# A change to a kernel

A Trainium2 kernel in raw Bass. Each change is traced through the code before it is run; then its result is given, and at the end why.

## The inputs

From the reference program:

~~~python
D_MODEL = 1024
BATCH = 1
SEQ = 256
DEPTH = 2
N_MIXERS = 2
A_HEADS = 8
A_HEAD_DIM = D_MODEL // A_HEADS
MOBA_BLOCK = 256
MOBA_TOPK = 3
MOBA_QCHUNK = 64
R_HEADS = 4
R_QK_DIM = D_MODEL // R_HEADS
R_V_DIM = 2 * D_MODEL // R_HEADS
R_CHUNK = 128
D_FF = 4 * D_MODEL
ROPE_THETA = 10000.0
EPS = 1e-6
NEG = -1e30
N_A = (DEPTH + 1) // 2
N_R = DEPTH // 2
kernel_name = "moba_retention_hybrid_trunk"
_drawn_inputs = setup_inputs
def setup_inputs(seed: int = 0) -> dict:
    key = jax.random.key(seed)
    ks = jax.random.split(key, 12)
    f32 = jnp.float32
    D = D_MODEL
    return {
        "x": jax.random.normal(ks[0], (BATCH, SEQ, D), f32),
        "norm_mix_g": 1.0 + 0.05 * jax.random.normal(ks[1], (DEPTH, D), f32),
        "norm_mlp_g": 1.0 + 0.05 * jax.random.normal(ks[2], (DEPTH, D), f32),
        "a_w_qkv": jax.random.normal(ks[3], (N_A, D, 3 * D), f32) * D ** -0.5,
        "a_q_gain": 1.0 + 0.05 * jax.random.normal(ks[4], (N_A, A_HEAD_DIM), f32),
        "a_k_gain": 1.0 + 0.05 * jax.random.normal(ks[5], (N_A, A_HEAD_DIM), f32),
        "a_w_o": jax.random.normal(ks[6], (N_A, D, D), f32) * D ** -0.5,
        "r_w_in": jax.random.normal(ks[7], (N_R, D, 6 * D), f32) * D ** -0.5,
        "r_w_out": jax.random.normal(ks[8], (N_R, 2 * D, D), f32) * (2 * D) ** -0.5,
        "mlp_w1": jax.random.normal(ks[9], (DEPTH, D, D_FF), f32) * D ** -0.5,
        "mlp_w2": jax.random.normal(ks[10], (DEPTH, D_FF, D), f32) * D_FF ** -0.5,
    }
def setup_inputs(seed=0):
    import zlib
    import numpy as np
    out = dict(_drawn_inputs(seed))
    spreads = {}
    factors = {'a_q_gain': 4.726, 'a_k_gain': 4.112}
    for name, (base, spread) in spreads.items():
        noise = np.random.default_rng([zlib.crc32(name.encode()), seed]).standard_normal(out[name].shape)
        drawn = base * np.exp(spread * noise) if base else spread * noise
        out[name] = __import__('jax').numpy.asarray(drawn.astype(out[name].dtype))
    for name, factor in factors.items():
        out[name] = (out[name] * factor).astype(out[name].dtype)
    return out
~~~

## The kernel

This version passes the check below. Parts that the changes do not touch are left out, as marked.

~~~python
from contextlib import ExitStack, contextmanager
import numpy as np
import concourse.bass as bass
from concourse import mybir
F32 = mybir.dt.float32
F32R = mybir.dt.float32r
BF16 = mybir.dt.bfloat16
ACT = mybir.ActivationFunctionType
ALU = mybir.AluOpType
AX = mybir.AxisListType.X
P = 128
SEQ = 256
D = 1024
FF = 4096
TT = SEQ // P
KD = D // P
KF = FF // P
HA = 8
HR = 4
DK = D // HR
DV = 2 * D // HR
THETA = 10000.0
EPS = 1e-6
NEG = -1e30
RING = 4
AHEAD = RING - 1
CH = 2048
NC = 512
MC = 256
C_QKV = 0
C_WO = C_QKV + 12
C_W1 = [C_WO + 4, 80]
C_W2 = [C_W1[0] + 16, 96]
C_QK = C_W2[0] + 16
C_VG = C_QK + 8
C_WOUT = C_VG + 16
CHUNKS = 112
B_QKV = 0
B_WO = 12
B_W1 = [16, 88]
B_W2 = [48, 120]
B_QK = 52
B_VG = 68
B_WOUT = 84
CROSS_W1 = [0, 24]
CROSS_QK = 16
TOK_WO = 6
TOK_VG = 10
TOK_WOUT = 18
TOK_W2 = [8, 20]
BANK_O = [3, 0]
GAIN = [0, 2, 1, 3]
WO_ORDER = [(0, 0), (1, 0), (0, 1), (1, 1)]
WOUT_ORDER = [(0, 0), (0, 1), (0, 2), (1, 0), (1, 1), (1, 2), (0, 3), (1, 3)]
QKV_ORDER = [0, 2, 1, 3, 4, 5]
SLOTS = 4 * 6 + 4
def attention_schedule():
    at = [[] for _ in range(SLOTS)]
    for k in range(0, SLOTS, 2):
        at[k].append(("high", k // 2 + AHEAD))
        at[LOW_AT.get(k + 1, k + 1)].append(("low", k // 2 + AHEAD))
    for b in range(4):
        for t in range(TT):
            p = 2 * b + t
            at[4 * b + 3 + t] += [("rope", p), ("raw", p)]
            at[4 * b + 4 + t].append(("left", p))
            at[max(4 * b + 4 + t, FACTORS_AT + 1)].append(("var", p))
            at[4 * b + 6 + t].append(("T", p))
    at[SQUARE_AT].append(("square", 0))
    at[FACTORS_AT].append(("factors", 0))
    for i in range(4):
        at[V_AT[i]].append(("v", i))
    for h in range(HA):
        at[S_AT[h]] += [("S", h), ("E", h)]
        at[S_AT[h] + 1].append(("N", h))
        at[P_AT[h]].append(("P", h))
        at[A_AT[h]].append(("A", h))
        at[O_AT[h]].append(("O", h))
    early = ["N", "rope", "high", "low", "v", "raw", "left", "square", "factors", "var", "T", "A", "P", "S", "E"]
    late = ["N", "A", "S", "v", "high", "O", "P", "E", "low"]
    for k in range(SLOTS):
        first_to_last = early if k < LATE else late
        at[k].sort(key=lambda what: (first_to_last.index(what[0]), what[1]))
    return at
SQUARE_AT = 1
FACTORS_AT = 5
S_AT = [12, 13, 15, 17, 20, 21, 22, 23]
P_AT = [14, 15, 17, 19, 22, 23, 24, 25]
A_AT = [20, 21, 21, 22, 24, 25, 26, 26]
O_AT = A_AT
V_AT = [19, 20, 23, 23]
LOW_AT = {17: 18}
LATE = 20
SCHEDULE = attention_schedule()
SQUARES_BEFORE = sum(what == "raw" for k in range(SQUARE_AT + 1) for what, _ in SCHEDULE[k])
PARTS = 3
class Ticks:
    def __init__(self, sem):
        self.sem, self.n, self.shift = sem, 0, 0
    def mark(self, instruction):
        instruction.then_inc(self.sem, 1)
        self.n += 1
        return self.n + self.shift
    def now(self):
        return self.n + self.shift
def program(nc, x_in, tables, a_w_qkv, a_w_o, r_w_in, r_w_out, mlp_w1, mlp_w2,
            out):
    rope_a, rope_r, decay, causal, consts_src, xT_src = tables
    with ExitStack() as ctx:
        def sb(name, shape, dt=F32):
            return ctx.enter_context(nc.sbuf_tensor(name, shape, dt))
        def sem(name):
            return ctx.enter_context(nc.semaphore(name))
        raw = sb("raw", [P, RING, CH])
# ... lines 115 to 131 left out
        nrm = sb("nrm", [P, 8, TT])
# ... lines 133 to 138 left out
        def at(name, offset, shape, dt=F32):
            return nc.alloc_sbuf_tensor_at(name, shape, dt, offset=arena_at + offset)
        KB = 1024
# ... lines 142 to 147 left out
        xT_in = at("xT_in", 24 * KB, [P, KD, SEQ])
# ... lines 149 to 163 left out
        acc = ctx.enter_context(nc.psum_tensor("acc", [P, 4, 512], F32))
        scr = ctx.enter_context(nc.psum_tensor("scr", [P, 4, 512], F32))
# ... lines 166 to 169 left out
        zeros_ready = sem("zeros_ready")
        table_loaded = sem("table_loaded")
        consts_in = sem("consts_in")
        xT_in_ready = [sem(f"xT_in_ready{n}") for n in range(2)]
        tables_in = sem("tables_in")
        mask_in = sem("mask_in")
        tables_r_in = sem("tables_r_in")
# ... lines 177 to 188 left out
        pl = Ticks(sem("pool_step"))
# ... lines 190 to 193 left out
        var_ready = sem("var_ready")
        pow_ready = sem("pow_ready")
        tables_g_ready = sem("tables_g_ready")
# ... lines 197 to 200 left out
        k_scaled = sem("k_scaled")
# ... lines 202 to 231 left out
        def token_chunks(w):
            return w.rearrange("(kg kt p) (n c) -> n kg p kt c", kt=4, p=P, c=NC)
        def feature_chunks(w):
            return w.rearrange("(kt p) (m c) -> m p kt c", p=P, c=MC)
# ... lines 236 to 239 left out
        def tok_view(ring, s):
            return ring[:, s, :].rearrange("p (kt c) -> p kt c", c=NC)
        def feat_view(ring, s):
            return ring[:, s, :].rearrange("p (kt c) -> p kt c", c=MC)
        block = ctx.enter_context(nc.Block())
        @block.sync
        def _(sp):
            def load(g, s, view, src):
                sp.wait_ge(lo_ready, 4 * g + (s + 1))
                sp.dma_start(view(raw, s), src).then_inc(raw_ready[s], 16)
            def load_w1(layer):
                with sp.Fori(0, 4) as i:
                    for s in range(RING):
                        load(i + C_W1[layer] // 4, s, feat_view, w1_w[layer][i * 4 + s])
            def load_w2(layer):
                with sp.Fori(0, 2) as n:
                    for kg in range(8):
                        load(n * 2 + (C_W2[layer] // 4 + kg // 4), kg % 4, tok_view,
                             w2_w[layer][n, kg])
            xv = x_in[0].rearrange("(t p) d -> p t d", p=P)
            def load_qkv(c):
                load(c // 4, c % 4, tok_view, qkv_w[QKV_ORDER[c // 2], c % 2])
            def load_xT(n):
                sp.dma_start(xT_in[:, 4 * n:4 * n + 4, :], xT_src[n]).then_inc(xT_in_ready[n], 16)
            def load_parts(c):
                for kt in range(4):
                    sp.dma_start(tok_view(raw, c)[:, kt, :],
                                 qkv_w[QKV_ORDER[c // 2], c % 2][:, kt, :]).then_inc(part_in[c][kt], 16)
            load_xT(0)
            load_parts(0)
            load_xT(1)
            load_parts(1)
            load_parts(2)
            sp.dma_start(rope_in[:], rope_a).then_inc(tables_in, 16)
            load_qkv(3)
            sp.dma_start(x[:], xv).then_inc(x_in_ready, 16)
            load_qkv(4)
            load_qkv(5)
            sp.dma_start(mask[:], causal).then_inc(mask_in, 16)
            for c in range(6, 12):
                load_qkv(c)
            for s, (n, kg) in enumerate(WO_ORDER):
                load(C_WO // 4, s, tok_view, wo_w[n, kg])
# ... lines 283 to 295 left out
            for n, t in ((0, 0), (0, 1), (1, 0)):
                sp.wait_ge(x_ready, 4 * 3 + 2 * n + t + 1)
                sp.dma_start(ov[:, t, n * NC:(n + 1) * NC],
                             x[:, t, n * NC:(n + 1) * NC]).then_inc(out_done, 16)
            for q in range(2):
                columns = slice(NC + q * SEQ, NC + (q + 1) * SEQ)
                sp.wait_ge(out_quarter_ready, q + 1)
                sp.dma_start(ov[:, 1, columns], x[:, 1, columns]).then_inc(out_done, 16)
            sp.wait_ge(out_done, 16 * 5)
        @block.gpsimd
        def _(pool):
            half_set = pl.mark(nc.gpsimd.memset(half[:], -0.5))
            pool.wait_ge(pl.sem, half_set)
            pool.wait_ge(tables_in, 16)
            for i in range(2):
                for t in range(TT):
                    for part in range(2):
                        pl.mark(nc.gpsimd.tensor_tensor(rope_g[:, i, t, part, :], rope_t[:, t, part, :],
                                                        gains[:, i, :], ALU.mult))
            npow = 0
            def power(dst, src, n):
                nonlocal npow
                npow += 1
                pool.wait_ge(var_ready, npow)
                nc.gpsimd.tensor_tensor(dst, src, half[:, 0:n], ALU.pow).then_inc(pow_ready, 1)
            def norm_power():
                power(nrm[:, 1, :], nrm[:, 0, :], TT)
            pool.wait_ge(pl.sem, pl.now())
            pool.sem_inc(tables_g_ready, 1)
            norm_power()
            for p_i in range(8):
                j, t = p_i // 2, p_i % 2
                ss = head_sums[:, p_i, :]
                if j % 2 == 0:
                    at_q = 24 + 8 * t + 4 * (j // 2)
                    power(small[:, at_q:at_q + 4], ss, 4)
                else:
                    pw = small[:, 8 + 4 * t:12 + 4 * t]
                    power(pw, ss, 4)
                    r4 = rot[:, t, :].rearrange("p (h d) -> p h d", d=P)
                    pool.wait_ge(pow_ready, npow)
                    pool.wait_ge(rot_sum_ready, p_i + 1)
                    nc.gpsimd.tensor_tensor(r4, r4, pw.unsqueeze(2).broadcast_to([P, 4, P]),
                                            ALU.mult).then_inc(k_scaled, 1)
            pool.wait_ge(oT_ready, HA)
            pool.dma_start(rope_r_sb[:], rope_r).then_inc(tables_r_in, 16)
            pool.dma_start(decay_sb[:], decay).then_inc(tables_r_in, 16)
            def mlp(layer):
                norm_power()
# ... lines 345 to 350 left out
        def _(pe):
            pe.sem_inc(used, RING)
            def chunk_in(g, s):
                pe.wait_ge(lo_ready, 4 * g + (s + 1 + RING))
            def three(dst, a_hi, a_lo, b_hi, b_lo, first, last):
                nc.tensor.matmul(dst, a_hi, b_hi, start=first, stop=False)
                nc.tensor.matmul(dst, a_hi, b_lo, start=False, stop=False)
                return nc.tensor.matmul(dst, a_lo, b_hi, start=False, stop=last)
            def token_chunk(c_g, s, first, last, k0, bank0, slot, lhs, after=lambda t: None,
                            close_second=False):
                parts = isinstance(c_g, int) and c_g == 0 and s < PARTS
# ... lines 362 to 384 left out
            def last_chunk(c_g, s, k0, lhs):
# ... lines 386 to 390 left out
                for q in range(2):
# ... lines 392 to 396 left out
                    m.then_inc(last_columns_ready, 1)
            def token_form(g0, s0, n_chunks, bank0, slot, lhs, before=lambda kg: None,
                           between=lambda kg: None, to_end=False):
                for kg in range(n_chunks):
                    if to_end and kg == n_chunks - 1:
                        last_chunk(g0 + (s0 + kg) // RING, (s0 + kg) % RING, 4 * kg, lhs)
                        continue
                    before(kg)
                    token_chunk(g0 + (s0 + kg) // RING, (s0 + kg) % RING, kg == 0,
                                kg == n_chunks - 1, 4 * kg, bank0, slot, lhs,
                                close_second=to_end and kg == n_chunks - 2)
                    between(kg)
            def wide_feature_form(g, s, bank0, hT_need=None):
# ... lines 410 to 421 left out
                m.then_inc(used, 1)
            def transpose_x(norm, kts):
                for t in range(TT):
                    for kt in kts:
                        if t == 0:
                            pe.wait_ge(hT_ready, 8 * norm + kt + 1)
                        pe.wait_ge(x_ready, 4 * (norm - 1) + 2 * (kt // 4) + t + 1)
                        m = nc.tensor.transpose(scr[:, kt % 4, t * P:(t + 1) * P],
                                                x[:, t, kt * P:(kt + 1) * P], ident)
                        if t == 1:
                            m.then_inc(xT_ready, 1)
            def early_x(norm):
                return lambda kg: transpose_x(norm, range(4)) if kg == 0 else None
            hT = (hT_hi, hT_lo)
            pe.wait_ge(zeros_ready, 1)
            for _ in range(6):
                nc.tensor.matmul(acc[:, 3, 0:SEQ], sT[:, 0:P], sT[:, 0:SEQ], start=True, stop=True)
            pe.wait_ge(consts_in, 16)
            def transpose_rot(p_i):
                if p_i // 2 % 2 == 0:
                    pe.wait_ge(rot_sum_ready, p_i + 1)
                else:
                    pe.wait_ge(k_scaled, 2 * (p_i // 4) + p_i % 2 + 1)
                if p_i >= 1:
                    pe.wait_ge(qkT_ready, p_i)
                for h in range(4):
                    m = nc.tensor.transpose(scr[:, 0, h * P:(h + 1) * P],
                                            rot[:, p_i % 2, h * P:(h + 1) * P], ident)
                m.then_inc(rotT_ready, 1)
            def scores(h):
                pe.wait_ge(qkT_ready, 4 + 4 * (h // 4))
                if h >= 1:
                    pe.wait_ge(m_ready, h)
                nc.tensor.matmul(scr[:, 2, 0:P], qkT[:, 0, h, 0:P], qkT[:, 1, h, 0:P],
                                 start=True, stop=True)
                nc.tensor.matmul(scr[:, 2, P:384], qkT[:, 0, h, P:SEQ], qkT[:, 1, h, :],
                                 start=True, stop=True).then_inc(s_ready, 1)
            def transpose_p(h):
                pe.wait_ge(p_ready, h + 1)
                if h >= 1:
                    pe.wait_ge(pT_ready, h)
                b = scr[:, 1, :]
                p = probs[:, h % 3, :]
                nc.tensor.transpose(b[:, 0:P], p[:, 0:P], ident)
                nc.tensor.transpose(b[:, P:2 * P], p[:, P:2 * P], ident)
                nc.tensor.transpose(b[:, 2 * P:384], p[:, 2 * P:384], ident).then_inc(pTp_ready, 1)
            def attend(h):
                pe.wait_ge(v_ready, 2 + 2 * (h // 4))
                pe.wait_ge(pT_ready, h + 1)
                if h == 1:
                    pe.wait_ge(qkT_ready, 8)
                if h >= 2:
                    pe.wait_ge(oT_ready, h - 1)
                bank = scr[:, BANK_O[h % 2], :]
                nc.tensor.matmul(bank[:, 0:SEQ], v_att[:, 0, h * P:(h + 1) * P], pT[:, h % 4, 0:SEQ],
                                 start=True, stop=False)
                nc.tensor.matmul(bank[:, P:SEQ], v_att[:, 1, h * P:(h + 1) * P],
                                 pT[:, h % 4, SEQ:384], start=False, stop=True).then_inc(o_ready, 1)
            def behind(k):
                for what, i in SCHEDULE[k]:
                    if what == "T":
                        transpose_rot(i)
                    elif what == "S":
                        scores(i)
                    elif what == "P":
                        transpose_p(i)
                    elif what == "A":
                        attend(i)
# ... lines 490 to 518 left out
            def z_transposes(h, t):
                pe.wait_ge(z_ready, h * 2 + (t + 1))
                pe.wait_ge(zT_ready, h * 2 + (t + 1))
                for a in range(4):
                    m = nc.tensor.transpose(scr[:, 3, a * P:(a + 1) * P],
                                            sg[:, t, a * P:(a + 1) * P], ident)
                m.then_inc(zTp_ready, 1)
            def head(h, first):
# ... lines 527 to 545 left out
                def decayed(dst, columns, t, first_term, last_term):
                    return three(dst, sT_hi[:, columns], sT_lo[:, columns], v_hi[:, t, :], v_lo[:, t, :],
                                 first_term, last_term)
                decayed(scr[:, 1, :], slice(0, P), 0, True, True).then_inc(y_ready, 1)
                decayed(scr[:, 2, :], slice(P, SEQ), 0, True, False)
                decayed(scr[:, 2, :], slice(SEQ, 384), 1, False, True).then_inc(y_ready, 1)
            head(0, True)
            with pe.Fori(1, HR) as h:
# ... lines 554 to 563 left out
        def _(act):
            def split(g, s):
                act.wait_ge(raw_ready[s], g * 16 + (16 if s >= PARTS else 0))
                act.wait_ge(used, 4 * g + (s + 1))
                nc.scalar.activation(hi[:, s, :], raw[:, s, :], ACT.Copy).then_inc(hi_ready, 1)
            def split_ahead(g, s):
                split(g + (s + AHEAD) // RING, (s + AHEAD) % RING)
            def norm_hi(norm, kts):
                for kt in kts:
                    act.wait_ge(xT_ready, 8 * (norm - 1) + kt + 1)
                    nc.scalar.activation(hT_hi[:, kt, :], scr[:, kt % 4, 0:SEQ], ACT.Copy,
                                         scale=gcol[:, GAIN[norm], kt:kt + 1]).then_inc(hT_hi_ready, 1)
            def norm_squares(norm):
                if norm == 0:
                    act.wait_ge(x_in_ready, 16)
                    if SQUARES_BEFORE:
                        act.wait_ge(squares_qk, 4 * SQUARES_BEFORE)
                    act.wait_ge(table_loaded, 1)
                for t in range(TT):
                    for n in range(2):
                        if norm + t + n > 0:
                            act.wait_ge(ssq_ready, 4 * norm + 2 * t + n)
                        nc.scalar.activation(junk[:], x[:, t, n * NC:(n + 1) * NC], ACT.Square,
                                             accum_out=ssq[:, t, n:n + 1]).then_inc(ssq_ready, 1)
            def first_hi(kts):
                for kt in kts:
                    act.wait_ge(xT_in_ready[kt // 4], 16)
                    nc.scalar.activation(hT_hi[:, kt, :], xT_in[:, kt, :], ACT.Copy,
                                         scale=gcol[:, GAIN[0], kt:kt + 1]).then_inc(hT_hi_ready, 1)
            def part_hi(c):
                for kt in range(4):
                    act.wait_ge(part_in[c][kt], 16)
                    nc.scalar.activation(tok_view(hi, c)[:, kt, :], tok_view(raw, c)[:, kt, :], ACT.Copy
                                         ).then_inc(part_hi_ready if kt < 3 else hi_ready, 1)
            act.dma_start(consts[:], consts_src).then_inc(consts_in, 16)
            act.wait_ge(zeros_ready, 1)
            nc.scalar.activation(junk[:, 0:1], sT[:, 0:1], ACT.Copy).then_inc(table_loaded, 1)
            act.wait_ge(consts_in, 16)
            first_hi(range(4))
            part_hi(0)
            first_hi(range(4, KD))
            part_hi(1)
            part_hi(2)
            def head_squares(p_i):
                j, t = p_i // 2, p_i % 2
                act.wait_ge(rope_read, p_i + 1)
                if p_i >= 1:
                    act.wait_ge(squares_qk, 4 * p_i)
                if p_i == SQUARES_BEFORE:
                    act.wait_ge(ssq_ready, 4)
                for h in range(4):
                    nc.scalar.activation(junk[:, h * P:(h + 1) * P], acc[:, p_i % 4, h * P:(h + 1) * P],
                                         ACT.Square, accum_out=head_sums[:, p_i, h:h + 1]
                                         ).then_inc(squares_qk, 1)
            def v_copy(i):
                j, t = 4 + i // 2, i % 2
                if t == 0:
                    act.wait_ge(tok0_ready, j + 1)
                else:
                    act.wait_ge(used, 2 * j + 2 + RING)
                if i == 0:
                    act.wait_ge(r_ready, 1)
                nc.scalar.activation(v_att[:, t, i // 2 * 512:(i // 2 + 1) * 512], acc[:, i, :], ACT.Copy,
                                     scale=nrm[:, 1, t:t + 1]).then_inc(v_ready, 1)
            def store_qkT(p_i):
                j, t = p_i // 2, p_i % 2
                act.wait_ge(rotT_ready, p_i + 1)
                nc.scalar.copy(qkT[:, j % 2, 4 * (j // 2):4 * (j // 2) + 4, t * P:(t + 1) * P],
                               scr[:, 0, :].rearrange("p (h t) -> p h t", t=P)
                               ).then_inc(qkT_ready, 1)
            def exponentials(h):
                act.wait_ge(m_ready, h + 1)
                for t, (a, b) in enumerate(((0, P), (P, 384))):
                    nc.scalar.activation(probs[:, h % 3, a:b], probs[:, h % 3, a:b], ACT.Exp,
                                         bias=small[:, 48 + 2 * (h % 4) + t:49 + 2 * (h % 4) + t],
                                         scale=small[:, 24 + 8 * t + h:25 + 8 * t + h],
                                         accum_out=small[:, 56 + 2 * (h % 4) + t:57 + 2 * (h % 4) + t]
                                         ).then_inc(e_ready, 1)
            def store_pT(h):
                act.wait_ge(pTp_ready, h + 1)
                if h >= 4:
                    act.wait_ge(o_ready, h - 3)
                nc.scalar.copy(pT[:, h % 4, :], scr[:, 1, 0:384]).then_inc(pT_ready, 1)
            def head_hi(h):
                act.wait_ge(o_ready, h + 1)
                nc.scalar.activation(oT_hi[:, h, :], scr[:, BANK_O[h % 2], 0:SEQ], ACT.Copy).then_inc(oT_hi_ready, 1)
# ... lines 650 to 707 left out
            def store_zT(h, t):
                act.wait_ge(zTp_ready, h * 2 + (t + 1))
                nc.scalar.activation(zT_hi[:, bass.ds(h * 4, 4), t * P:(t + 1) * P],
                                     scr[:, 3, :].rearrange("p (a t) -> p a t", t=P),
                                     ACT.Copy).then_inc(zT_hi_ready, 1)
            def head(h, first):
# ... lines 714 to 737 left out
                for t in range(TT):
# ... lines 739 to 742 left out
                    nc.scalar.activation(sg[:, t, :], acc[:, 2 + t, :], ACT.Silu,
                                         scale=nrm[:, 1, t:t + 1]).then_inc(sg_ready, 1)
                for t in range(TT):
                    act.wait_ge(y_ready, h * 2 + (t + 1))
# ... lines 747 to 763 left out
        def _(dve):
# ... lines 765 to 769 left out
            def split(g, s):
                dve.wait_ge(hi_ready, 4 * g + (s + 1))
                nc.vector.tensor_tensor(lo[:, s, :], raw[:, s, :], hi[:, s, :].bitcast(F32),
                                        ALU.subtract).then_inc(lo_ready, 1)
            def split_ahead(g, s):
                split(g + (s + AHEAD) // RING, (s + AHEAD) % RING)
            def norm_lo(norm, kts):
                for kt in kts:
                    dve.wait_ge(hT_hi_ready, 8 * norm + kt + 1)
                    nc.vector.scalar_tensor_tensor(hT_lo[:, kt, :], scr[:, kt % 4, 0:SEQ],
                                                   gcol[:, GAIN[norm], kt:kt + 1],
                                                   hT_hi[:, kt, :].bitcast(F32), ALU.mult,
                                                   ALU.subtract).then_inc(hT_ready, 1)
            def own(instruction):
                dve.wait_ge(dv.sem, dv.mark(instruction))
            npow = 0
            def power_done():
                nonlocal npow
                npow += 1
                dve.wait_ge(pow_ready, npow)
            def norm_factors(norm):
                dve.wait_ge(ssq_ready, 4 * norm + 4)
                own(nc.vector.tensor_tensor(nrm[:, 0, :], ssq[:, :, 0], ssq[:, :, 1], ALU.add))
                nc.vector.tensor_scalar(nrm[:, 0, :], nrm[:, 0, :], 1.0 / D, EPS, ALU.mult,
                                        ALU.add).then_inc(var_ready, 1)
                power_done()
                own(nc.vector.tensor_tensor(nrm[:, 2, :], nrm[:, 1, :], nrm[:, 1, :], ALU.mult))
                nc.vector.tensor_scalar(nrm[:, 4, :], nrm[:, 2, :], 1.0 / DV, None,
                                        ALU.mult).then_inc(r_ready, 1)
                dve.wait_ge(r_ready, norm + 1)
            def first_lo(kts):
                dve.wait_ge(consts_in, 16)
                for kt in kts:
                    dve.wait_ge(hT_hi_ready, kt + 1)
                    nc.vector.scalar_tensor_tensor(hT_lo[:, kt, :], xT_in[:, kt, :],
                                                   gcol[:, GAIN[0], kt:kt + 1],
                                                   hT_hi[:, kt, :].bitcast(F32), ALU.mult,
                                                   ALU.subtract).then_inc(hT_ready, 1)
            def part_lo(c):
                for kt in range(4):
                    if kt < 3:
                        dve.wait_ge(part_hi_ready, 3 * c + kt + 1)
                    else:
                        dve.wait_ge(hi_ready, c + 1)
                    nc.vector.tensor_tensor(tok_view(lo, c)[:, kt, :], tok_view(raw, c)[:, kt, :],
                                            tok_view(hi, c)[:, kt, :].bitcast(F32), ALU.subtract
                                            ).then_inc(part_lo_ready if kt < 3 else lo_ready, 1)
            def first_factors():
                norm_factors(0)
                own(nc.vector.tensor_scalar(nrm[:, 5, :], nrm[:, 0, :], EPS, None, ALU.mult))
                own(nc.vector.tensor_scalar(nrm[:, 6, :], nrm[:, 0, :], EPS * P, None, ALU.mult))
            nc.vector.memset(sT[:], 0.0).then_inc(zeros_ready, 1)
            first_lo(range(4))
            part_lo(0)
            first_lo(range(4, KD))
            part_lo(1)
            part_lo(2)
            def rope(p_i):
                j, t = p_i // 2, p_i % 2
                raw4 = acc[:, p_i % 4, :].rearrange("p (h d) -> p h d", d=P)
                cos, sin = [rope_g[:, j % 2, t, part, :].unsqueeze(1).broadcast_to([P, 4, P])
                            for part in range(2)]
                u4 = stage_b[:, t, :].rearrange("p (h d) -> p h d", d=P)
                r4 = rot[:, t, :].rearrange("p (h d) -> p h d", d=P)
                if t == 0:
                    dve.wait_ge(tok0_ready, j + 1)
                else:
                    dve.wait_ge(used, 2 * j + 2 + RING)
                if p_i == 0:
                    dve.wait_ge(tables_g_ready, 1)
                if p_i >= 2:
                    dve.wait_ge(rotT_ready, p_i - 1)
                sin_done = dv.mark(nc.vector.tensor_tensor(u4, raw4, sin, ALU.mult))
                nc.vector.tensor_tensor(r4, raw4, cos, ALU.mult).then_inc(rope_read, 1)
                dve.wait_ge(dv.sem, sin_done)
                dve.wait_ge(rope_read, p_i + 1)
                ur = stage_b[:, t, :].rearrange("p (h o d) -> p h o d", o=2, d=64)[:, :, ::-1, :]
                rr = rot[:, t, :].rearrange("p (h o d) -> p h o d", o=2, d=64)
                nc.vector.tensor_tensor(rr, rr, ur, ALU.add).then_inc(rot_sum_ready, 1)
            def head_left(p_i):
                dve.wait_ge(squares_qk, 4 * p_i + 4)
                dve.sem_inc(acc_free, 1)
            def head_variance(p_i):
                j, t = p_i // 2, p_i % 2
                ss = head_sums[:, p_i, :]
                dve.wait_ge(squares_qk, 4 * p_i + 4)
                if j % 2 == 0:
                    i = nc.vector.tensor_scalar(ss, ss, nrm[:, 6, t:t + 1], None, ALU.add)
                else:
                    i = nc.vector.tensor_scalar(ss, ss, 1.0 / P, nrm[:, 5, t:t + 1], ALU.mult, ALU.add)
                i.then_inc(var_ready, 1)
            def v_left(i):
                dve.wait_ge(v_ready, i + 1)
                dve.sem_inc(acc_free, 1)
            def masked(h):
                dve.wait_ge(s_ready, h + 1)
                if h == 0:
                    dve.wait_ge(mask_in, 16)
                dve.wait_ge(pow_ready, 1 + 4 * (h // 4) + 2)
                if h >= 3:
                    dve.wait_ge(pTp_ready, h - 2)
                mx = small[:, 40 + 2 * (h % 4):42 + 2 * (h % 4)]
                for t, (a, b) in enumerate(((0, P), (P, 384))):
                    dv.mark(nc.vector.tensor_tensor_reduce(
                        out=probs[:, h % 3, a:b], in0=scr[:, 2, a:b], in1=mask[:, a:b], scale=1.0,
                        scalar=-3e38, op0=ALU.add, op1=ALU.max, accum_out=mx[:, t:t + 1]))
                dve.wait_ge(dv.sem, dv.now())
                fq = small[:, 24:40].rearrange("p (t h) -> p t h", t=2)[:, :, h]
                nc.vector.scalar_tensor_tensor(small[:, 48 + 2 * (h % 4):50 + 2 * (h % 4)], mx, -1.0, fq,
                                               ALU.mult, ALU.mult).then_inc(m_ready, 1)
            def normalised(h):
                dve.wait_ge(e_ready, 2 * h + 2)
                rs = small[:, 56 + 2 * (h % 4):58 + 2 * (h % 4)]
                own(nc.vector.reciprocal(rs, rs))
                for t, (a, b) in enumerate(((0, P), (P, 384))):
                    i = nc.vector.tensor_scalar(probs[:, h % 3, a:b], probs[:, h % 3, a:b],
                                                rs[:, t:t + 1], None, ALU.mult)
                i.then_inc(p_ready, 1)
            def head_lo(h):
                dve.wait_ge(oT_hi_ready, h + 1)
                nc.vector.tensor_tensor(oT_lo[:, h, :], scr[:, BANK_O[h % 2], 0:SEQ], oT_hi[:, h, :].bitcast(F32),
                                        ALU.subtract).then_inc(oT_ready, 1)
            for k in range(SLOTS):
                for what, i in SCHEDULE[k]:
# ... lines 894 to 898 left out
                        head_left(i)
                    elif what == "factors":
                        first_factors()
                    elif what == "var":
                        head_variance(i)
                    elif what == "v":
                        v_left(i)
# ... lines 906 to 908 left out
                        normalised(i)
                    elif what == "O":
                        head_lo(i)
            npow += 8
            def update_x(stage, n, c_last, slot, n_tok, scale=None, tiles=range(TT)):
                for t in tiles:
                    if t == 0:
                        dve.wait_ge(tok0_ready, n_tok + 1)
                    else:
                        dve.wait_ge(used, c_last + 1 + RING)
                    xs = x[:, t, n * NC:(n + 1) * NC]
                    if scale is None:
                        i = nc.vector.tensor_tensor(xs, acc[:, slot + t, :], xs, ALU.add)
                    else:
                        i = nc.vector.scalar_tensor_tensor(xs, acc[:, slot + t, :], nrm[:, 2, t:t + 1],
                                                           xs, ALU.mult, ALU.add)
                    i.then_inc(x_ready, 1)
                    dve.wait_ge(x_ready, 4 * stage + 2 * n + t + 1)
                    dve.sem_inc(acc_free, 1)
# ... lines 928 to 933 left out
            norm_lo(1, range(4, KD))
            def mlp(layer, norm):
                norm_factors(norm)
                split_ahead(C_W1[layer] // 4, 0)
                with dve.Fori(0, 4) as i:
                    for s in range(4):
# ... lines 940 to 943 left out
                        dve.wait_ge(cross_ready, cross)
                        nc.vector.tensor_tensor(sq, pair, sq, ALU.add).then_inc(dv.sem, 1)
                        dve.wait_ge(dv.sem, i * 4 + (dv.n + s + 1))
                        dve.sem_inc(acc_free, 2)
                        nc.vector.scalar_tensor_tensor(sq, sq, 0.0, sq, ALU.max,
                                                       ALU.mult).then_inc(sq_ready, 1)
                        split(i + (C_W1[layer] // 4 + 1), s)
                        k = bass.ds(i * 8 + 2 * s, 2)
# ... lines 952 to 966 left out
            def last_update():
                xs = x[:, 1, NC:2 * NC]
                dve.wait_ge(used, C_W2[1] + 8 + 6 + 1 + RING)
                own(nc.vector.scalar_tensor_tensor(xs, acc[:, 3, :], nrm[:, 2, 1:2], xs, ALU.mult, ALU.add))
                update_x(3, 1, None, 2, TOK_W2[1] + 1, scale=2, tiles=[0])
                for q in range(2):
                    xq = x[:, 1, NC + q * SEQ:NC + (q + 1) * SEQ]
                    dve.wait_ge(last_columns_ready, q + 1)
                    nc.vector.scalar_tensor_tensor(xq, scr[:, q, 0:SEQ], nrm[:, 2, 1:2], xq, ALU.mult,
                                                   ALU.add).then_inc(out_quarter_ready, 1)
# ... lines 977 to 998 left out
            def z_lo(h, t):
                dve.wait_ge(zT_hi_ready, h * 2 + (t + 1))
                k = bass.ds(h * 4, 4)
                nc.vector.tensor_tensor(zT_lo[:, k, t * P:(t + 1) * P],
                                        scr[:, 3, :].rearrange("p (a t) -> p a t", t=P),
                                        zT_hi[:, k, t * P:(t + 1) * P].bitcast(F32),
                                        ALU.subtract).then_inc(zT_ready, 1)
            def head(h, first):
# ... lines 1007 to 1036 left out
                for t in range(TT):
                    nc.vector.scalar_tensor_tensor(sg[:, t, :], scr[:, 1 + t, :], small[:, 22 + t:23 + t],
                                                   sg[:, t, :], ALU.mult, ALU.mult).then_inc(z_ready, 1)
            def own_r(instruction, h, k):
                instruction.then_inc(dv.sem, 1)
                dve.wait_ge(dv.sem, h * 2 + (dv.n + k + 1))
# ... lines 1043 to 1062 left out
    def angles(width):
        h = width // 2
        inv = (f(THETA) ** (-np.arange(h, dtype=f) / f(h))).astype(f)
        a = (pos[:, None] * inv[None, :]).astype(f).astype(np.float64)
        return np.cos(a), np.sin(a)
# ... lines 1068 to 1079 left out
    low = np.where(k <= q, 0.0, NEG)
    mask = np.concatenate([low, np.zeros((P, P)), low], 1)
    return [rope_a, np.ascontiguousarray(rope_r), decay.astype(f), mask.astype(f), np.eye(P, dtype=f)]
def laid_out(rope_a, ident, x, norm_mix_g, norm_mlp_g, a_q_gain, a_k_gain):
    gains = np.concatenate([norm_mix_g, norm_mlp_g]).reshape(4, KD, P).transpose(2, 0, 1)
    consts = np.concatenate([ident, gains.reshape(P, 4 * KD)], 1)
    xT = x[0].T.reshape(2, 4, P, SEQ).transpose(0, 2, 1, 3)
    head_gains = [np.broadcast_to(g.reshape(1, P), (P, P)) for g in (a_q_gain, a_k_gain)]
    rope_in = np.concatenate([rope_a.reshape(P, 4 * P), *head_gains], 1)
    return np.ascontiguousarray(rope_in), np.ascontiguousarray(consts), np.ascontiguousarray(xT)
_INS = ["x", "a_w_qkv", "a_w_o", "r_w_in",
        "r_w_out", "mlp_w1", "mlp_w2"]
def kernel(**inputs):
# ... lines 1093 to 1098 left out
    rope_in, consts, xT = laid_out(rope_a, ident, *[np.asarray(inputs[k]) for k in (
        "x", "norm_mix_g", "norm_mlp_g", "a_q_gain", "a_k_gain")])
# ... lines 1101 to 1103 left out
    for n, a in named.items():
        arrays[f"in_{n}"] = a
        aps[n] = nc.dram_tensor(f"in_{n}", a.shape, mybir.dt.from_np(a.dtype), kind="ExternalInput").ap()
    out = nc.dram_tensor("out_x", (1, SEQ, D), F32, kind="ExternalOutput").ap()
# ... lines 1108 to 1110 left out
~~~

## The check

Each version is built for the chip and then run in the instruction-level simulator with its race detector on. The run must end, and the outputs must be finite and agree with the reference within bounds. A version can fail by a data race, a semaphore race, a deadlock, NaN or inf, wrong values, a read of memory that it has not written, or a refusal by the build. The simulator fills memory that was never written with NaN and refuses most reads of bytes that still belong to an earlier tile.

## Change 1, to the kernel above

~~~diff
--- before.py
+++ after.py
@@ -64,7 +64,7 @@
             p = 2 * b + t
             at[4 * b + 3 + t] += [("rope", p), ("raw", p)]
             at[4 * b + 4 + t].append(("left", p))
-            at[max(4 * b + 4 + t, FACTORS_AT + 1)].append(("var", p))
+            at[VAR_AT[p]].append(("var", p))
             at[4 * b + 6 + t].append(("T", p))
     at[SQUARE_AT].append(("square", 0))
     at[FACTORS_AT].append(("factors", 0))
@@ -76,23 +76,35 @@
         at[P_AT[h]].append(("P", h))
         at[A_AT[h]].append(("A", h))
         at[O_AT[h]].append(("O", h))
-    early = ["N", "rope", "high", "low", "v", "raw", "left", "square", "factors", "var", "T", "A", "P", "S", "E"]
+    at[KEYS_AT].append(("keys", 0))
+    at[SCALES_AT].append(("scales", 0))
+    first = ["T", "factors", "square", "high", "var", "keys", "rope", "low", "raw", "left"]
+    early = ["N", "scales", "rope", "high", "low", "v", "raw", "left", "var", "T", "A", "P", "S", "E"]
     late = ["N", "A", "S", "v", "high", "O", "P", "E", "low"]
     for k in range(SLOTS):
-        first_to_last = early if k < LATE else late
-        at[k].sort(key=lambda what: (first_to_last.index(what[0]), what[1]))
+        first_to_last = first if k < EARLY else early if k < LATE else late
+        at[k].sort(key=lambda what: (first_to_last.index(what[0]), VAR_ORDER.index(what[1]) if what[0] == "var"
+                                     else what[1]))
     return at
-SQUARE_AT = 1
-FACTORS_AT = 5
+VAR_AT = [9, 9, 8, 9, 12, 13, 16, 17]
+VAR_ORDER = [2, 3, 0, 1, 4, 5, 6, 7]
+SQUARE_AT = 7
+FACTORS_AT = 8
+KEYS_AT = 9
+SCALES_AT = 14
 S_AT = [12, 13, 15, 17, 20, 21, 22, 23]
 P_AT = [14, 15, 17, 19, 22, 23, 24, 25]
 A_AT = [20, 21, 21, 22, 24, 25, 26, 26]
 O_AT = A_AT
 V_AT = [19, 20, 23, 23]
-LOW_AT = {17: 18}
+LOW_AT = {1: 3, 3: 4, 17: 18}
+EARLY = 10
 LATE = 20
 SCHEDULE = attention_schedule()
-SQUARES_BEFORE = sum(what == "raw" for k in range(SQUARE_AT + 1) for what, _ in SCHEDULE[k])
+SQUARES_BEFORE = sum(what == "raw" for k in range(SQUARE_AT) for what, _ in SCHEDULE[k])
+POWER_NO = [VAR_ORDER.index(p) + 2 if VAR_ORDER.index(p) >= 4 else VAR_ORDER.index(p) + 1 for p in range(8)]
+NORM_POWER_NO = 5
+XT_PIECES = [range(0, 1), range(1, 2), range(2, 4), range(4, KD)]
 PARTS = 3
 class Ticks:
     def __init__(self, sem):
@@ -170,7 +182,7 @@
         zeros_ready = sem("zeros_ready")
         table_loaded = sem("table_loaded")
         consts_in = sem("consts_in")
-        xT_in_ready = [sem(f"xT_in_ready{n}") for n in range(2)]
+        xT_in_ready = [sem(f"xT_in_ready{n}") for n in range(4)]
         tables_in = sem("tables_in")
         mask_in = sem("mask_in")
         tables_r_in = sem("tables_r_in")
@@ -260,23 +272,26 @@
             def load_qkv(c):
                 load(c // 4, c % 4, tok_view, qkv_w[QKV_ORDER[c // 2], c % 2])
             def load_xT(n):
-                sp.dma_start(xT_in[:, 4 * n:4 * n + 4, :], xT_src[n]).then_inc(xT_in_ready[n], 16)
-            def load_parts(c):
-                for kt in range(4):
+                kts = slice(XT_PIECES[n].start, XT_PIECES[n].stop)
+                sp.dma_start(xT_in[:, kts, :], xT_src[:, kts, :]).then_inc(xT_in_ready[n], 16)
+            def load_parts(c, kts=range(4)):
+                for kt in kts:
                     sp.dma_start(tok_view(raw, c)[:, kt, :],
                                  qkv_w[QKV_ORDER[c // 2], c % 2][:, kt, :]).then_inc(part_in[c][kt], 16)
-            load_xT(0)
-            load_parts(0)
+            load_parts(0, [0])
             load_xT(1)
+            load_parts(0, [1])
+            load_xT(2)
+            load_parts(0, [2, 3])
+            load_xT(3)
             load_parts(1)
             load_parts(2)
             sp.dma_start(rope_in[:], rope_a).then_inc(tables_in, 16)
-            load_qkv(3)
+            for c in range(3, 7):
+                load_qkv(c)
             sp.dma_start(x[:], xv).then_inc(x_in_ready, 16)
-            load_qkv(4)
-            load_qkv(5)
             sp.dma_start(mask[:], causal).then_inc(mask_in, 16)
-            for c in range(6, 12):
+            for c in range(7, 12):
                 load_qkv(c)
             for s, (n, kg) in enumerate(WO_ORDER):
                 load(C_WO // 4, s, tok_view, wo_w[n, kg])
@@ -312,18 +327,17 @@
                     for part in range(2):
                         pl.mark(nc.gpsimd.tensor_tensor(rope_g[:, i, t, part, :], rope_t[:, t, part, :],
                                                         gains[:, i, :], ALU.mult))
+                pool.wait_ge(pl.sem, pl.now())
+                pool.sem_inc(tables_g_ready, 1)
             npow = 0
             def power(dst, src, n):
                 nonlocal npow
                 npow += 1
-                pool.wait_ge(var_ready, npow)
+                pool.wait_ge(var_ready, npow + 1 if npow < NORM_POWER_NO else npow)
                 nc.gpsimd.tensor_tensor(dst, src, half[:, 0:n], ALU.pow).then_inc(pow_ready, 1)
             def norm_power():
                 power(nrm[:, 1, :], nrm[:, 0, :], TT)
-            pool.wait_ge(pl.sem, pl.now())
-            pool.sem_inc(tables_g_ready, 1)
-            norm_power()
-            for p_i in range(8):
+            def head_power(p_i):
                 j, t = p_i // 2, p_i % 2
                 ss = head_sums[:, p_i, :]
                 if j % 2 == 0:
@@ -337,6 +351,11 @@
                     pool.wait_ge(rot_sum_ready, p_i + 1)
                     nc.gpsimd.tensor_tensor(r4, r4, pw.unsqueeze(2).broadcast_to([P, 4, P]),
                                             ALU.mult).then_inc(k_scaled, 1)
+            for p_i in VAR_ORDER[:4]:
+                head_power(p_i)
+            norm_power()
+            for p_i in VAR_ORDER[4:]:
+                head_power(p_i)
             pool.wait_ge(oT_ready, HA)
             pool.dma_start(rope_r_sb[:], rope_r).then_inc(tables_r_in, 16)
             pool.dma_start(decay_sb[:], decay).then_inc(tables_r_in, 16)
@@ -434,7 +453,7 @@
                 return lambda kg: transpose_x(norm, range(4)) if kg == 0 else None
             hT = (hT_hi, hT_lo)
             pe.wait_ge(zeros_ready, 1)
-            for _ in range(6):
+            for _ in range(4):
                 nc.tensor.matmul(acc[:, 3, 0:SEQ], sT[:, 0:P], sT[:, 0:SEQ], start=True, stop=True)
             pe.wait_ge(consts_in, 16)
             def transpose_rot(p_i):
@@ -585,23 +604,28 @@
                             act.wait_ge(ssq_ready, 4 * norm + 2 * t + n)
                         nc.scalar.activation(junk[:], x[:, t, n * NC:(n + 1) * NC], ACT.Square,
                                              accum_out=ssq[:, t, n:n + 1]).then_inc(ssq_ready, 1)
-            def first_hi(kts):
-                for kt in kts:
-                    act.wait_ge(xT_in_ready[kt // 4], 16)
+            def first_hi(n):
+                for kt in XT_PIECES[n]:
+                    act.wait_ge(xT_in_ready[n], 16)
                     nc.scalar.activation(hT_hi[:, kt, :], xT_in[:, kt, :], ACT.Copy,
                                          scale=gcol[:, GAIN[0], kt:kt + 1]).then_inc(hT_hi_ready, 1)
-            def part_hi(c):
-                for kt in range(4):
+            def part_hi(c, kts=range(4)):
+                for kt in kts:
                     act.wait_ge(part_in[c][kt], 16)
                     nc.scalar.activation(tok_view(hi, c)[:, kt, :], tok_view(raw, c)[:, kt, :], ACT.Copy
                                          ).then_inc(part_hi_ready if kt < 3 else hi_ready, 1)
             act.dma_start(consts[:], consts_src).then_inc(consts_in, 16)
+            act.dma_start(xT_in[:, 0:1, :], xT_src[:, 0:1, :]).then_inc(xT_in_ready[0], 16)
             act.wait_ge(zeros_ready, 1)
             nc.scalar.activation(junk[:, 0:1], sT[:, 0:1], ACT.Copy).then_inc(table_loaded, 1)
             act.wait_ge(consts_in, 16)
-            first_hi(range(4))
-            part_hi(0)
-            first_hi(range(4, KD))
+            first_hi(0)
+            part_hi(0, [0])
+            first_hi(1)
+            part_hi(0, [1])
+            first_hi(2)
+            part_hi(0, [2, 3])
+            first_hi(3)
             part_hi(1)
             part_hi(2)
             def head_squares(p_i):
@@ -787,26 +811,28 @@
                 nonlocal npow
                 npow += 1
                 dve.wait_ge(pow_ready, npow)
-            def norm_factors(norm):
+            def norm_variance(norm):
                 dve.wait_ge(ssq_ready, 4 * norm + 4)
                 own(nc.vector.tensor_tensor(nrm[:, 0, :], ssq[:, :, 0], ssq[:, :, 1], ALU.add))
-                nc.vector.tensor_scalar(nrm[:, 0, :], nrm[:, 0, :], 1.0 / D, EPS, ALU.mult,
-                                        ALU.add).then_inc(var_ready, 1)
-                power_done()
+                return nc.vector.tensor_scalar(nrm[:, 0, :], nrm[:, 0, :], 1.0 / D, EPS, ALU.mult, ALU.add)
+            def norm_scales(norm):
                 own(nc.vector.tensor_tensor(nrm[:, 2, :], nrm[:, 1, :], nrm[:, 1, :], ALU.mult))
                 nc.vector.tensor_scalar(nrm[:, 4, :], nrm[:, 2, :], 1.0 / DV, None,
                                         ALU.mult).then_inc(r_ready, 1)
                 dve.wait_ge(r_ready, norm + 1)
+            def norm_factors(norm):
+                norm_variance(norm).then_inc(var_ready, 1)
+                power_done()
+                norm_scales(norm)
             def first_lo(kts):
-                dve.wait_ge(consts_in, 16)
                 for kt in kts:
                     dve.wait_ge(hT_hi_ready, kt + 1)
                     nc.vector.scalar_tensor_tensor(hT_lo[:, kt, :], xT_in[:, kt, :],
                                                    gcol[:, GAIN[0], kt:kt + 1],
                                                    hT_hi[:, kt, :].bitcast(F32), ALU.mult,
                                                    ALU.subtract).then_inc(hT_ready, 1)
-            def part_lo(c):
-                for kt in range(4):
+            def part_lo(c, kts=range(4)):
+                for kt in kts:
                     if kt < 3:
                         dve.wait_ge(part_hi_ready, 3 * c + kt + 1)
                     else:
@@ -815,14 +841,16 @@
                                             tok_view(hi, c)[:, kt, :].bitcast(F32), ALU.subtract
                                             ).then_inc(part_lo_ready if kt < 3 else lo_ready, 1)
             def first_factors():
-                norm_factors(0)
+                norm_variance(0).then_inc(var_ready, 1)
+                dve.wait_ge(var_ready, 1)
                 own(nc.vector.tensor_scalar(nrm[:, 5, :], nrm[:, 0, :], EPS, None, ALU.mult))
                 own(nc.vector.tensor_scalar(nrm[:, 6, :], nrm[:, 0, :], EPS * P, None, ALU.mult))
             nc.vector.memset(sT[:], 0.0).then_inc(zeros_ready, 1)
-            first_lo(range(4))
-            part_lo(0)
-            first_lo(range(4, KD))
-            part_lo(1)
+            dve.wait_ge(consts_in, 16)
+            for c in range(2):
+                for kt in range(4):
+                    first_lo([4 * c + kt])
+                    part_lo(c, [kt])
             part_lo(2)
             def rope(p_i):
                 j, t = p_i // 2, p_i % 2
@@ -837,6 +865,8 @@
                     dve.wait_ge(used, 2 * j + 2 + RING)
                 if p_i == 0:
                     dve.wait_ge(tables_g_ready, 1)
+                if p_i == 2:
+                    dve.wait_ge(tables_g_ready, 2)
                 if p_i >= 2:
                     dve.wait_ge(rotT_ready, p_i - 1)
                 sin_done = dv.mark(nc.vector.tensor_tensor(u4, raw4, sin, ALU.mult))
@@ -865,7 +895,7 @@
                 dve.wait_ge(s_ready, h + 1)
                 if h == 0:
                     dve.wait_ge(mask_in, 16)
-                dve.wait_ge(pow_ready, 1 + 4 * (h // 4) + 2)
+                dve.wait_ge(pow_ready, POWER_NO[4 * (h // 4) + 1])
                 if h >= 3:
                     dve.wait_ge(pTp_ready, h - 2)
                 mx = small[:, 40 + 2 * (h % 4):42 + 2 * (h % 4)]
@@ -899,6 +929,11 @@
                         head_left(i)
                     elif what == "factors":
                         first_factors()
+                    elif what == "keys":
+                        dve.wait_ge(k_scaled, 2)
+                    elif what == "scales":
+                        dve.wait_ge(pow_ready, NORM_POWER_NO)
+                        norm_scales(0)
                     elif what == "var":
                         head_variance(i)
                     elif what == "v":
@@ -909,7 +944,7 @@
                         normalised(i)
                     elif what == "O":
                         head_lo(i)
-            npow += 8
+            npow += 9
             def update_x(stage, n, c_last, slot, n_tok, scale=None, tiles=range(TT)):
                 for t in tiles:
                     if t == 0:
@@ -1083,7 +1118,7 @@
 def laid_out(rope_a, ident, x, norm_mix_g, norm_mlp_g, a_q_gain, a_k_gain):
     gains = np.concatenate([norm_mix_g, norm_mlp_g]).reshape(4, KD, P).transpose(2, 0, 1)
     consts = np.concatenate([ident, gains.reshape(P, 4 * KD)], 1)
-    xT = x[0].T.reshape(2, 4, P, SEQ).transpose(0, 2, 1, 3)
+    xT = x[0].T.reshape(KD, P, SEQ).transpose(1, 0, 2)
     head_gains = [np.broadcast_to(g.reshape(1, P), (P, P)) for g in (a_q_gain, a_k_gain)]
     rope_in = np.concatenate([rope_a.reshape(P, 4 * P), *head_gains], 1)
     return np.ascontiguousarray(rope_in), np.ascontiguousarray(consts), np.ascontiguousarray(xT)
~~~

### Trace

1. Hunks in order.
- Schedule: var moves to `VAR_AT`; `keys` and `scales` are added; a `first` order covers k<10; square goes to 7, factors to 8; `LOW_AT` delays low 3 and low 4. `SQUARES_BEFORE`, `POWER_NO`, `NORM_POWER_NO` and `XT_PIECES` change.
- `xT_in_ready` becomes four semaphores.
- SP: xT pieces interleave with chunk parts; x and mask load after chunk 6.
- Pool: `tables_g_ready` rises twice; powers run 2,3,0,1, norm, 4..7, with shifted `var_ready` waits.
- PE: four warm-up matmuls instead of six.
- ACT: piece 0 of xT loads on its own queue; `first_hi` and `part_hi` interleave.
- DVE: `norm_factors` splits; `first_lo`/`part_lo` interleave; rope 2 waits for tables 2; masked uses `POWER_NO`; `npow += 9`.
- Host: xT becomes [P, KD, SEQ].

2. The sorts. Slots below 10 hold only T, factors, square, high, var, keys, rope, low, raw and left, all in `first`. Scales sits at 14, in `early`. The last T is at 19, so `late` misses nothing. No `index` call fails, and every constant exists before `SCHEDULE` is formed.
DVE runs: 3: rope0, low3; 4: rope1, low4, left0; 5: low5, left1; 7: rope2, low6; 8: factors, var2, rope3, left2; 9: var3, var0, var1, keys, low7, left3; 11: rope4, low8; 12: rope5, left4, var4, S0; 14: N1, scales.

3. xT layout. Old rows (n, kt, p) and new rows (kt, p) both map feature kt*128+p to partition p. `xT_src[:, kts, :]` matches `xT_in[:, kts, :]`, and the pieces 0, 1, 2-3, 4-7 cover all eight. SP never calls `load_xT(0)`; ACT alone raises `xT_in_ready[0]`, to 16. Each `first_hi(n)` waits for its own piece, so each byte has a writer before its read.

4. Interleaved splits. ACT produces hi kt 0, part 0, kt 1, part 1, kt 2-3, parts 2-3, kt 4-7, then chunks 1 and 2. DVE needs hT 1, part 1, hT 2, part 2, and so on. `part_hi_ready` values 3c+kt+1 run 1..3, 4..6, 7..9 in ACT order, and `hi_ready` closes each chunk. DVE waits on `consts_in` once, ahead of its first gcol read. PE's use of these inside `token_chunk` is left out; the counts and their order per semaphore are kept.

5. Could delaying x stop the loads? `load` for c=6 wants `lo_ready` 7. `chunk_in` adds RING to the same count, so four come in advance and only chunks 0..2 must be split, which `part_lo` does before any slot. x and mask then go out before c=7, which needs low 3, in slot 3. Nothing in that chain needs x.

6. `var_ready` by hand. `first_factors` gives 1; var2 2, var3 3, var0 4, var1 5, var4..7 6..9. Pool's powers 1..4 wait for 2,3,4,5: pairs 2,3,0,1. Power 5 is the norm and waits for 5; its operand was signalled at 1. Powers 6..9 wait for 6..9. `POWER_NO` is 3,4,1,2,6,7,8,9, so masked heads 0-3 wait for 4 (p1 done) and heads 4-7 for 7 (p5 done). Scales waits for 5. The next norm expects 10 on both engines: Pool's `npow` is 9 before it, and DVE, which no longer calls `power_done` in the first norm, gets `npow += 9`.

7. Does head variance read nrm 5 and 6 ready? `dve.wait_ge(var_ready, 1)` precedes reads of nrm[0], and `own` waits out both writes. nrm[1] is read only in scales after power 5; ACT's v copy waits `r_ready` 1, which scales raises in slot 14, with v copies from 19. nrm[0] is rewritten only by a later norm, after that pow wait.

8. Squares. Raw slots are 3, 4, 7, ..., so with k<7 `SQUARES_BEFORE` is 2. In slot 7 `first` puts square ahead of raw. `norm_squares(0)` waits `squares_qk` 8, and `head_squares(2)` waits `ssq_ready` 4, so junk is handed over both ways.
Now `head_squares(0)` is the first large junk writer and no longer meets the `table_loaded` wait. Is its write to junk[:,0:128] ordered after the one-column table activation? It waits `rope_read` 1, reached through `tok0_ready` from PE, which needs chunks 0 and 1 split, hence ACT's `hi_ready` increments on later instructions. The Trainium skill (PSUM page) calls the ScalarE queue strict FIFO, and an increment attached to an instruction fires at its completion. The kernel also rests on engine-ordered completion when SP reloads raw after only the fourth part's `lo_ready`. This chain orders the write.

9. A cycle in slots 6 to 9? ACT 6: store T0, then high 6; ACT 7: store T1, square, raw2; ACT 8: high 7, raw3. T0 needs rope0 and chunk 3's place on PE, which needs low 3 from DVE slot 3, behind rope0 only. low 6 needs high 6, after T0: available. rope2 needs `rotT_ready` 1; rope3 needs 2 and `used` 8, chunk 3. Factors needs square (x loaded, squares 8); var2 needs squares 12 from raw2, which needs rope2, one slot earlier. var3 needs raw3, which needs rope3 in slot 8. Keys waits `k_scaled` 2: Pool needs var2, var3 and `rot_sum_ready` 4, all issued before keys on DVE. high 7 needs load 7, needing low 3. The circle stays open.

10. Later trips. T2 and T3 want `k_scaled` 1 and 2; T6 and T7 want 3 and 4, and Pool's key order is 2,3,6,7. rope4 waits `rotT_ready` 3, T2 at PE slot 10; ACT stores it there after high 8, which needs chunk 4 finished and load 8 (low 4). `acc_free` still rises p0, p1, p2, p3 in slots 4, 5, 8, 9, before chunks 4 and 6 reuse the banks. At the end, high 16 and low 16 in slots 26 and 27 are unchanged.

11. Memory hazards of the new order. Pool rewrites small[8:12] for p6 only after var6, behind DVE's `k_scaled` 2 wait. Query powers write 24:28, 32:36, then 28:32, 36:40, disjoint from what heads 0-3 read. rope0 uses table 0 after the first `tables_g_ready`; rope2 uses table 1 after the second, each raised after `pool.wait_ge(pl.sem, pl.now())`. acc is read by ACT after `rope_read`, so DVE and ACT do not meet on a bank. Fewer warm-up matmuls remove only unused writes.

12. No fault appears in the printed lines. The riskiest new access is the junk write of `head_squares(0)`, closed by the `rope_read` chain; next is the reordered `var_ready`, closed by the count in step 6. The left-out PE waits in `token_chunk` remain the doubt. The forecast is a pass.

Verdict before the run: it passes the check (chance of passing: 86 in 100).

### Result

The version passed the check. It also gave the right result on a Trainium2 chip.

## Why change 1 passed

A near version failed with a semaphore race:

~~~text
SemaphoreRace: Pool (I-539) waits for semaphore $145 var_ready >= 2, which can be met by DVE (I-4521) (incremented it to 2) and also by DVE (I-4526) (incremented it to 5): on hardware the wait may pass after either.
~~~

From that version to this one:

~~~diff
--- before.py
+++ after.py
@@ -334,5 +334,5 @@
                 nonlocal npow
                 npow += 1
-                pool.wait_ge(var_ready, npow)
+                pool.wait_ge(var_ready, npow + 1 if npow < NORM_POWER_NO else npow)
                 nc.gpsimd.tensor_tensor(dst, src, half[:, 0:n], ALU.pow).then_inc(pow_ready, 1)
             def norm_power():
@@ -842,5 +842,6 @@
                                             ).then_inc(part_lo_ready if kt < 3 else lo_ready, 1)
             def first_factors():
-                own(norm_variance(0))
+                norm_variance(0).then_inc(var_ready, 1)
+                dve.wait_ge(var_ready, 1)
                 own(nc.vector.tensor_scalar(nrm[:, 5, :], nrm[:, 0, :], EPS, None, ALU.mult))
                 own(nc.vector.tensor_scalar(nrm[:, 6, :], nrm[:, 0, :], EPS * P, None, ALU.mult))
@@ -930,5 +931,4 @@
                         first_factors()
                     elif what == "keys":
-                        dve.sem_inc(var_ready, 1)
                         dve.wait_ge(k_scaled, 2)
                     elif what == "scales":
~~~

The fragile place is `var_ready`, one counter for the norm variance and eight head variances, on which Pool's powers wait.

In the near version `first_factors` did not raise `var_ready`; its `own` raised only `dv.sem`. Slots 8 and 9 ran var2, var3, var0, var1 (values 1 to 4), then "keys" issued `dve.sem_inc(var_ready, 1)`, making 5. So I-4521, raising it to 2, is likely var3's `tensor_scalar`, and I-4526 likely the bare `sem_inc`. The message shows the race: the wait can be met by an increment that it did not count and that is ordered neither after the wait nor after the increments that it counted. The skill's PSUM page gives the mechanism: sequencer-only semaphore operations wait only for dispatch of earlier engine instructions, not completion. Nothing printed makes DVE wait for var3, var0 or var1 before that `sem_inc`; their `squares_qk` waits concern ACT. Pool's `>= 2` could thus pass with var3's head sums unfinished. The earlier var2 is followed by rope3, whose `rope_read` wait covers it, which fits the report naming 2.

Here the norm's increment rides on its instruction, `norm_variance(0).then_inc(var_ready, 1)`, and `dve.wait_ge(var_ready, 1)` settles it before any head variance. The bare increment is gone, and `npow + 1 if npow < NORM_POWER_NO else npow` shifts Pool's waits to 2, 3, 4, 5, then 5. The near version on a chip: not run.

The trace in hindsight. The forecast was right. Step 6 decided it: recounted, `var_ready` is 1 for the norm, 2 to 5 for pairs 2, 3, 0, 1 and 6 to 9 for pairs 4 to 7; the first five powers wait for 2, 3, 4, 5, 5. It checks values but not whether each increment is attached to its producer, which is what the near version broke; step 7 quotes `dve.wait_ge(var_ready, 1)` for operand order alone. Steps 4, 5, 8, 9 and 10 lean on left-out `token_chunk` lines for PE's waits and `tok0_ready`. The pass settles these in the simulator, and the chip run gave a right result.

To carry over. When one engine's increments of a shared counter are reordered, check that each is attached to the compute instruction producing the data, or that its predecessors are waited out first, or that it is ordered after every wait that does not count it; a bare `sem_inc` behind unfinished engine work can satisfy an earlier wait.
